# A change to a kernel

A Trainium2 kernel in raw Bass. Each change is traced through the code before it is run; then its result is given, and at the end why.

## The inputs

From the reference program:

~~~python
D_MODEL = 1024
BATCH = 1
SEQ = 256
DEPTH = 4
N_MIXERS = 3
BLK = 128
D_FF = 2816
PLE_DIM = 256
LN_EPS = 1e-5
ROPE_THETA = 10000.0
DEEPNORM_ALPHA = (2 * DEPTH) ** 0.25
DEEPNORM_BETA = (8 * DEPTH) ** -0.25
SB_HEADS = 16
SB_HEAD_DIM = 64
SWA_Q_HEADS = 16
SWA_KV_HEADS = 2
SWA_HEAD_DIM = 64
SWA_WINDOW = 128
DIL_HEADS = 16
DIL_HEAD_DIM = 64
DIL_GROUPS = ((128, 1), (512, 4), (2048, 16))
N_SB = (DEPTH + 2) // 3
N_SWA = (DEPTH + 1) // 3
N_DIL = DEPTH // 3
NEG_INF = -1e30
kernel_name = 'hybrid_interleaved_sb_swa_dilated_macaron'
_drawn_inputs = setup_inputs
def setup_inputs(seed: int = 0) -> dict:
    key = jax.random.key(seed)
    ks = jax.random.split(key, 18)
    f32 = jnp.float32
    def nrm(k, shape, scale):
        return jax.random.normal(k, shape, f32) * scale
    sb_w = SB_HEADS * SB_HEAD_DIM
    swa_in = (SWA_Q_HEADS + 2 * SWA_KV_HEADS) * SWA_HEAD_DIM
    swa_w = SWA_Q_HEADS * SWA_HEAD_DIM
    dil_in = len(DIL_GROUPS) * 3 * DIL_HEADS * DIL_HEAD_DIM
    dil_w = DIL_HEADS * DIL_HEAD_DIM
    return {
        'x': nrm(ks[0], (BATCH, SEQ, D_MODEL), 1.0),
        'p': nrm(ks[1], (DEPTH, BATCH, SEQ, PLE_DIM), 1.0),
        'ffn1_w_in': nrm(ks[2], (DEPTH, D_MODEL, 2 * D_FF), D_MODEL ** -0.5),
        'ffn1_w_out': nrm(ks[3], (DEPTH, D_FF, D_MODEL), D_FF ** -0.5 * DEEPNORM_BETA),
        'ffn2_w_in': nrm(ks[4], (DEPTH, D_MODEL, 2 * D_FF), D_MODEL ** -0.5),
        'ffn2_w_out': nrm(ks[5], (DEPTH, D_FF, D_MODEL), D_FF ** -0.5 * DEEPNORM_BETA),
        'ln_g': 1.0 + nrm(ks[6], (DEPTH, 3, D_MODEL), 0.02),
        'ln_b': nrm(ks[7], (DEPTH, 3, D_MODEL), 0.02),
        'sb_w_in': nrm(ks[8], (N_SB, D_MODEL, 3 * sb_w), D_MODEL ** -0.5),
        'sb_w_out': nrm(ks[9], (N_SB, sb_w, D_MODEL), sb_w ** -0.5 * DEEPNORM_BETA),
        'swa_w_in': nrm(ks[10], (N_SWA, D_MODEL, swa_in), D_MODEL ** -0.5),
        'swa_sinks': nrm(ks[11], (N_SWA, SWA_Q_HEADS), 0.5),
        'swa_w_out': nrm(ks[12], (N_SWA, swa_w, D_MODEL), swa_w ** -0.5 * DEEPNORM_BETA),
        'dil_w_in': nrm(ks[13], (N_DIL, D_MODEL, dil_in), D_MODEL ** -0.5),
        'dil_w_out': nrm(ks[14], (N_DIL, dil_w, D_MODEL), dil_w ** -0.5 * DEEPNORM_BETA),
        'ple_w_proj': nrm(ks[15], (DEPTH, PLE_DIM, D_MODEL), PLE_DIM ** -0.5),
        'ple_w_gate': nrm(ks[16], (DEPTH, D_MODEL, D_MODEL), D_MODEL ** -0.5),
    }
def setup_inputs(seed=0):
    import zlib
    import numpy as np
    out = dict(_drawn_inputs(seed))
    spreads = {}
    factors = {'swa_sinks': 24.833}
    for name, (base, spread) in spreads.items():
        noise = np.random.default_rng([zlib.crc32(name.encode()), seed]).standard_normal(out[name].shape)
        drawn = base * np.exp(spread * noise) if base else spread * noise
        out[name] = __import__('jax').numpy.asarray(drawn.astype(out[name].dtype))
    for name, factor in factors.items():
        out[name] = (out[name] * factor).astype(out[name].dtype)
    return out
~~~

## The kernel

This version passes the check below. Parts that the changes do not touch are left out, as marked.

~~~python
from contextlib import ExitStack
import concourse.bass as bass
from concourse import mybir
F32 = mybir.dt.float32
F32R = mybir.dt.float32r
I32 = mybir.dt.int32
AX = mybir.AxisListType
ALU = mybir.AluOpType
ACT = mybir.ActivationFunctionType
P = 128
D = 1024
S = 256
NT = S // P
# ... lines 14 to 16 left out
HD = 64
# ... lines 18 to 31 left out
DIL = ((128, 1), (512, 4), (2048, 16))
NG = len(DIL)
DW = 3 * P
CLS = 4
CW = S // CLS
CONST = {}
_at = 0
for _name, _n in (("ident", P), ("lower", P), ("ones", P), ("kill", 2 * P), ("swa", 3 * P),
                  ("dil", 2 * DW), ("cq", 64), ("rq", 128), ("ck", 64), ("rk", 128),
# ... lines 41 to 44 left out
def mixer_of(l):
    return ("sb", "swa", "dil")[l % 3]
class Signal:
    def __init__(self, sem):
        self.sem, self.place = sem, {}
    def note(self, *key):
        self.place[key] = len(self.place) + 1
    def at(self, *key):
        return self.place[key]
def steps_of(l):
    kind = mixer_of(l)
# ... lines 56 to 58 left out
    for hh in range(2):
        if kind == "dil":
            steps += [(what, hh, g) for g in range(NG) for what in "qk"] + [("v", hh, g) for g in range(NG)]
# ... lines 62 to 64 left out
def bank_of(kind, what, hh, g=0):
    if kind == "dil":
        return {"q": 6 if (hh, g) == (1, 0) else 0, "k": 2, "v": (6, 0, 2)[g]}[what]
    if kind == "swa":
        return {"q": 2 * hh, "kv": 4}[what]
    return 2 * hh
# ... lines 71 to 82 left out
def build_program(nc, A, out):
    ctx = ExitStack()
    with ctx:
# ... lines 86 to 116 left out
        qT = part(NG * 4 * S).rearrange("p (g c s) -> p g c s", g=NG, c=4)
        kT = part(NG * 4 * S).rearrange("p (g c s) -> p g c s", g=NG, c=4)
        vv = part(NG * NT * BLK).rearrange("p (g t n) -> p g t n", g=NG, t=NT)
# ... lines 120 to 127 left out
        o = part(4 * S).rearrange("p (c t m) -> p c t m", c=4, t=NT)
# ... lines 129 to 134 left out
        q1t = qT[:, 2].rearrange("p c s -> p (c s)").rearrange("p (t n) -> p t n", t=NT)
        kvt = kT[:, 1:3].rearrange("p g c s -> p (g c s)")[:, 0:NT * 256].rearrange("p (t n) -> p t n", t=NT)
# ... lines 137 to 139 left out
        sw = pair_buffer(qT)
        ssp = pair_buffer(kT)
        sa = pair_buffer(vv)
        sph, spl = (v.rearrange("p c t m -> p (c t m)").rearrange("p (b h n) -> p b h n", b=2, h=2) for v in (hth[:, 0:6], htl[:, 0:6]))
        ps = ctx.enter_context(nc.psum_tensor("ps", [P, 8, BLK], F32))
# ... lines 145 to 147 left out
        def sb_o(h):
            return ps[:, h // 2, h % 2 * S:(h % 2 + 1) * S]
        sb_oall = ps[:, 0:2, :].rearrange("p b (c t m) -> p (b c) t m", c=2, t=NT)
        vst = vv[:, 1:3].rearrange("p g t n -> p (g t) n")
        def by_class(of):
            return of.rearrange("p k t m -> p k (t m)").rearrange("p k (w r) -> p k r w", r=CLS)
        def classes(of):
            return of.rearrange("p k t m -> p k (t m)").rearrange("p k (r w) -> p k r w", r=CLS)
        def dil_o():
            return ps[:, 2:4, :].rearrange("p b (c r w) -> p (b c) r w", c=2, r=CLS)
        def swa_tile(t):
            return slice(t * P, (1 + 2 * t) * P)
        def swa_keys(t, sink):
            return slice(t * (P + 1), t * (P + 1) + (t + 1) * P + sink)
# ... lines 162 to 165 left out
        def y_bank(i, t, c):
            kind, l = stages[i][0:2]
            if kind == "mix" and mixer_of(l) != "dil":
                return (4 if c else {"sb": 2, "swa": 0}[mixer_of(l)]) + t
            return 4 + 2 * t + c
        def x_bank(i, t, c):
            after_swa = i and stages[i - 1][0] == "mix" and mixer_of(stages[i - 1][1]) == "swa"
# ... lines 173 to 177 left out
        def signal(name):
            return Signal(ctx.enter_context(nc.semaphore(name)))
        def semaphore(name):
# ... lines 181 to 184 left out
        w_used = semaphore("w_used")
        x_landed = [semaphore(f"x_landed{t}") for t in range(NT)]
        i_landed = semaphore("i_landed")
        c_landed = semaphore("c_landed")
        g_landed = semaphore("g_landed")
        b_landed = semaphore("b_landed")
        p_landed = semaphore("p_landed")
        stored = [semaphore(f"stored{t}") for t in range(NT)]
        acc_ready = signal("acc_ready")
        t_ready = signal("t_ready")
        th_done = signal("th_done")
        tl_done = signal("tl_done")
        gs_done = signal("gs_done")
        silu_done = signal("silu_done")
        h_done = signal("h_done")
        x_new = signal("x_new")
        mean_done = signal("mean_done")
        xn_done = signal("xn_done")
        xph_done = signal("xph_done")
        xpl_done = signal("xpl_done")
        ssq_done = signal("ssq_done")
# ... lines 206 to 211 stand in the diff
        eT_done = signal("eT_done")
        ln_done = signal("ln_done")
        sp_done = signal("sp_done")
        cum_done = signal("cum_done")
        a_done = signal("a_done")
        o_done = signal("o_done")
        sig_done = signal("sig_done")
        own_act = semaphore("own_act")
        own_dve = semaphore("own_dve")
        mh_done = semaphore("mh_done")
        masks_done = semaphore("masks_done")
        stages = []
        u = 0
        for l in range(DEPTH):
            for kind in ("ffn1", "mix", "ffn2", "ple"):
                n = {"ffn1": 66, "ffn2": 66, "ple": 10, "mix": 8 + sum(units_of(s[0]) for s in steps_of(l) if s[0] != "attn")}[kind]
                stages.append((kind, l, len(stages), u, n))
                u += n
        UNITS = u
        NST = len(stages)
        ends = {}
        scaled = set()
        def note_stream(key, i):
            for t in range(NT):
                for c in range(2):
                    t_ready.note(key, i, t, c), th_done.note(key, i, t, c), tl_done.note(key, i, t, c)
        note_stream("x", 0)
        for kind, l, i, u0, n in stages:
            if kind in ("ffn1", "ffn2"):
                for j in range(NJ + 1):
                    own = 2 if j else 4
                    ends["gate", i, j] = u0 + ffn_base(j) + own
                    ends["up", i, j] = u0 + ffn_base(j) + 2 * own
                    silu_done.note(i, j), h_done.note(i, j)
                    th_done.note("h", i, j), tl_done.note("h", i, j)
                    if j:
                        gs_done.note(i, j)
                    else:
                        t_ready.note("h", i)
            elif kind == "mix":
                at = u0
                for what, hh, g in steps_of(l):
                    if what != "attn":
                        at += units_of(what)
                        ends[what, i, hh, g] = at
                        if what != "v" and mixer_of(l) == "sb":
                            for part in range(2):
                                ends[what, i, hh, g, part] = at - 2 + 2 * part
                                tok_done.note(what, i, hh, g, part)
                            if what == "q":
                                scaled.update(range(at - 4, at))
                        elif what != "v":
                            tok_done.note(what, i, hh, g)
# ... lines 265 to 270 stand in the diff
                            for s in range(STEPS):
                                acc_ready.note("z", i, hh, s), s_done.note(i, hh, s), e_done.note(i, hh, s), p_done.note(i, hh, s)
                                t_ready.note("e", i, hh, s), eT_done.note(i, hh, s)
                            acc_ready.note("o", i, hh)
                            if hh == 0:
                                xph_done.note(i), xpl_done.note(i)
                    else:
                        for h in range(PAIRS):
                            for one in (ln_done, sp_done, cum_done, a_done):
                                one.note(i, hh, h)
                            acc_ready.note("z", i, hh, h)
                        acc_ready.note("o", i, hh)
                if mixer_of(l) == "swa":
                    t_ready.note("kv", i, 0, 0), t_ready.note("q", i, 0, 0)
                    acc_ready.note("q", i)
                    for s in range(STEPS):
                        if s == STEPS - 1:
                            acc_ready.note("o", i, 0)
                        acc_ready.note("z", i, s), s_done.note(i, s), e_done.note(i, s), p_done.note(i, s)
                        t_ready.note("e", i, s), eT_done.note(i, s)
                        if s == 1:
                            t_ready.note("q", i, 1, 0)
                    acc_ready.note("o", i, 1)
                else:
                    o_done.note(i)
                for c in range(2):
                    th_done.note("o", i, c), tl_done.note("o", i, c)
            else:
                ends["gate", i] = u0 + 8
                t_ready.note("p", i), th_done.note("p", i), tl_done.note("p", i), acc_ready.note("gate", i)
                for t in range(NT):
                    sig_done.note(i, t)
            ends["y", i] = u0 + n
            acc_ready.note("y", i, 0), acc_ready.note("y", i, 1)
            for t in range(NT):
                x_new.note(i, t, 0), x_new.note(i, t, 1)
                if kind != "ple":
                    mean_done.note(i, t), xn_done.note(i, t), ssq_done.note(i, t), rstd_done.note(i, t)
# ... lines 309 to 317 left out
        def _(sp):
# ... lines 319 to 362 left out
            for kind, l, i, u0, n in stages:
# ... lines 364 to 368 left out
                elif kind == "mix":
                    name = mixer_of(l)
# ... lines 371 to 386 left out
                    if name != "dil":
# ... lines 388 to 416 left out
        def _(act):
            st = {"u": 0, "own": 0}
            def own(ins):
                st["own"] += 1
                ins.then_inc(own_act, 1)
                act.wait_ge(own_act, st["own"])
            def split(n=1):
                for _ in range(n):
# ... lines 425 to 429 left out
                    if u >= RING:
                        act.wait_ge(w_used, u - RING + 1)
                    act.activation(wh[:, u % RING, :], raw[:, u % RAWS, :], ACT.Copy,
                                   scale=HD ** -0.5 if u in scaled else 1.0).then_inc(hi_done, 1)
            def stream_t(key, i, t):
                for c in range(2):
                    wait(act, t_ready, key, i, t, c)
                    act.activation(xh[:, 4 * c:4 * c + 4, t, :], ps[:, x_bank(i, t, c), :].rearrange("p (k m) -> p k m", m=P),
                                   ACT.Copy).then_inc(th_done.sem, 1)
            def hidden_t(i):
                act.wait_ge(t_ready.sem, t_ready.at("h", i))
                for t in range(NT):
                    ins = act.activation(hth[:, 0:4, t, :], ps[:, 4 + t, :].rearrange("p (c m) -> p c m", m=P), ACT.Copy)
                ins.then_inc(th_done.sem, 1)
            def hidden_hi(i, j):
                act.wait_ge(h_done.sem, h_done.at(i, j))
                act.activation(hth[:, h_slot(j):h_slot(j) + 2].rearrange("p c t m -> p c (t m)"), hs, ACT.Copy).then_inc(th_done.sem, 1)
            def silu(i, j):
# ... lines 448 to 450 left out
                else:
                    act.wait_ge(w_used, ends["gate", i, 0])
# ... lines 453 to 455 left out
            def to(u0, n):
                split(u0 + n - st["u"])
# ... lines 458 to 469 left out
            def boundary(kind, i):
                if kind == "ple":
                    split(1)
                    act.wait_ge(w_used, ends["gate", i])
# ... lines 474 to 481 left out
            def copy_t(kind, i, what, hh, g):
                wait(act, t_ready, what, i, hh, g)
                n = 2 if what == "kv" else 4
                dst = kT[:, g] if what != "q" else qT[:, hh if kind == "swa" else g]
                pair = head_bank(kind, what, hh)
                for t in range(NT):
                    if kind == "dil" and (what, g) != ("k", 0):
                        ins = act.activation(dst.rearrange("p c (r w) -> p c r w", r=CLS)[:, :, :, t * CW // NT:(t + 1) * CW // NT],
                                             ps[:, pair + t, :].rearrange("p (c w r) -> p c r w", c=4, r=CLS), ACT.Copy)
                    else:
                        ins = act.activation(dst[:, 0:n, t * P:(t + 1) * P],
                                             ps[:, pair + t, 0:n * P].rearrange("p (c m) -> p c m", m=P), ACT.Copy)
                ins.then_inc(th_done.sem, 1)
            def dil(i, u0):
                def exps(hh, s):
                    act.wait_ge(s_done.sem, s_done.at(i, hh, s))
                    for m in range(2):
                        n = 2 * s + m
# ... lines 500 to 505 stand in the diff
                def out_half(hh):
                    act.wait_ge(acc_ready.sem, acc_ready.at("o", i, hh))
                    if hh == 0:
                        act.activation(by_class(o), dil_o(), ACT.Copy).then_inc(o_done.sem, 1)
                    else:
                        act.activation(by_class(xh[:, 4:8]), dil_o(), ACT.Copy).then_inc(th_done.sem, 1)
                for hh in range(2):
                    b = 36 * hh
                    late = None
                    for g in range(NG):
                        for what in "qk":
                            b += 4
                            to(u0, b + 3)
                            if late:
                                copy_t("dil", i, *late)
                            to(u0, b + 4)
                            late = what, hh, g
                            if late == ("q", 0, 2):
                                wait(act, tl_done, "x", i, 1, 1)
                                act.activation(classes(hth), by_class(xh), ACT.Copy).then_inc(xph_done.sem, 1)
                    to(u0, b + 7)
                    copy_t("dil", i, *late)
                    to(u0, b + 8)
                    exps(hh, 0)
# ... lines 530 to 547 stand in the diff
                    act.wait_ge(s_done.sem, s_done.at(i, s))
                    for m in range(2):
                        for t in range(NT):
                            w, n = swa_keys(t, 1), 4 * s + 2 * m + t
                            ins = act.activation(ssc[:, s % 3, m, w], ssc[:, s % 3, m, w], ACT.Exp, bias=nmx[:, 0, n:n + 1], scale=-1.0,
                                                 accum_out=nmx[:, 1, n:n + 1])
                    ins.then_inc(e_done.sem, 1)
                def evacuate(s):
                    act.wait_ge(t_ready.sem, t_ready.at("e", i, s))
                    act.activation(eT[:, s % 2], ps[:, 6:8, 0:3 * P], ACT.Copy).then_inc(eT_done.sem, 1)
                def half_out(hh):
                    act.wait_ge(w_used, ends["q", i, 1, 0])
                    act.wait_ge(acc_ready.sem, acc_ready.at("o", i, hh))
                    act.activation(xh[:, 4 * hh:4 * hh + 4], swa_o(hh), ACT.Copy).then_inc(th_done.sem, 1)
                to(u0, 10)
                copy_t("swa", i, "kv", 0, 0)
                to(u0, 12)
                copy_t("swa", i, "q", 0, 0)
                to(u0, 14)
# ... lines 567 to 580 left out
            def half0_out(i):
                act.wait_ge(w_used, ends["y", i] - 8)
                wait(act, o_done, i)
                act.activation(xh[:, 0:4], o, ACT.Copy).then_inc(th_done.sem, 1)
            def sb(i, u0):
                def logs(hh, h):
# ... lines 587 to 590 left out
                    own(act.activation(w, zpair(h), ACT.Abs))
                    own(act.activation(w, w, ACT.Exp, scale=-1.0))
# ... lines 593 to 596 left out
                for hh in range(2):
# ... lines 598 to 615 left out
                    if hh == 0:
                        act.activation(o, sb_oall, ACT.Copy).then_inc(o_done.sem, 1)
                    else:
                        act.activation(xh[:, 4:8], sb_oall, ACT.Copy).then_inc(th_done.sem, 1)
            def ple(i):
                split(2)
                wait(act, t_ready, "p", i)
                act.activation(pth[:], ps[:, 0, :].rearrange("p (c t m) -> p c t m", c=2, t=NT), ACT.Copy).then_inc(th_done.sem, 1)
# ... lines 624 to 633 left out
            for kind, l, i, u0, n in stages:
                assert st["u"] == u0 + LEAD, (kind, st["u"], u0)
                if i == 1:
                    act.wait_ge(c_landed, 16)
                    act.wait_ge(p_landed, 16)
                    act.activation(ident_r[:], ident, ACT.Copy).then_inc(masks_done, 1)
                    act.activation(lower_r[:], const("lower"), ACT.Copy).then_inc(masks_done, 1)
                    act.activation(ones_r[:], const("ones"), ACT.Copy).then_inc(masks_done, 1)
                    act.activation(kill_r[:], const("kill").rearrange("p (b q) -> p b q", b=2), ACT.Copy).then_inc(masks_done, 1)
# ... lines 643 to 645 left out
                elif kind == "mix":
                    if mixer_of(l) == "sb":
# ... lines 648 to 650 left out
                    {"sb": sb, "swa": swa, "dil": dil}[mixer_of(l)](i, u0)
# ... lines 652 to 660 left out
        def _(dve):
            st = {"u": 0, "own": 0}
            def own(ins):
                st["own"] += 1
                ins.then_inc(own_dve, 1)
                dve.wait_ge(own_dve, st["own"])
            def split(n=1):
                for _ in range(n):
# ... lines 669 to 673 left out
                    if u in scaled:
                        ins = dve.scalar_tensor_tensor(wl[:, u % RING, :], raw[:, u % RAWS, :], HD ** -0.5, wh[:, u % RING, :].bitcast(F32),
# ... lines 676 to 690 left out
            def hidden_lo(i, j):
                dve.wait_ge(th_done.sem, th_done.at("h", i, j))
                at = slice(h_slot(j), h_slot(j) + 2)
                dve.tensor_tensor(htl[:, at].rearrange("p c t m -> p c (t m)"), hs, hth[:, at].rearrange("p c t m -> p c (t m)").bitcast(F32),
                                  ALU.subtract).then_inc(tl_done.sem, 1)
            def gate_sum(i, j):
                dve.wait_ge(w_used, ends["gate", i, j])
                dve.tensor_reduce(gs, ps[:, 0:2, :].rearrange("p c (r n) -> p c n r", r=2), AX.X, ALU.add).then_inc(gs_done.sem, 1)
            def hidden(i, j):
                dve.wait_ge(w_used, ends["up", i, j])
                if j:
                    own(dve.tensor_reduce(us, ps[:, 2:4, :].rearrange("p c (r n) -> p c n r", r=2), AX.X, ALU.add))
# ... lines 703 to 709 left out
            def to(u0, n):
                split(u0 + n - st["u"])
# ... lines 712 to 725 left out
            def y_wait(kind, i, t, c):
                if t == 0:
                    wait(dve, acc_ready, "y", i, c)
                else:
                    dve.wait_ge(w_used, ends["y", i] - (0 if c else 1 if kind == "ple" else 2))
            def residual(kind, i, t, c):
                y_wait(kind, i, t, c)
                h = slice(c * BLK, (c + 1) * BLK)
                return dve.scalar_tensor_tensor(x[:, t, h], x[:, t, h], ALPHA, ps[:, y_bank(i, t, c), :], ALU.mult, ALU.add,
                                                accum_out=rsum[:, t, c:c + 1])
            def center(i, t, ins):
                own(ins)
# ... lines 738 to 744 left out
            def scale(i, t):
                wait(dve, xn_done, i, t)
                wait(dve, rstd_done, i, t)
                for c in range(2):
                    h = slice(c * BLK, (c + 1) * BLK)
                    dve.scalar_tensor_tensor(x[:, t, h], xn[:, t, h], rstd[:, t, :], gb[:, 1, h], ALU.mult,
                                             ALU.add).then_inc(x_new.sem, 1)
            def embed(i, t):
                for c in range(2):
# ... lines 754 to 756 left out
                    h = slice(c * BLK, (c + 1) * BLK)
                    own(dve.tensor_tensor(eg[:, t, h], eg[:, t, h], ps[:, 2 * t + c, :], ALU.mult))
# ... lines 759 to 777 left out
            def rotate(dst, bank, n, cs, t):
                c = const(cs[0])[:, t * 32:(t + 1) * 32].unsqueeze(1).broadcast_to((P, 2 * n, 32))
                r = const(cs[1])[:, t * HD:(t + 1) * HD].rearrange("p (w d) -> p w d", w=2).unsqueeze(1).broadcast_to((P, n, 2, 32))
                v = ps[:, bank, 0:n * HD]
                dve.tensor_tensor(ra[:, 0:n * HD].rearrange("p (g d) -> p g d", d=32), v.rearrange("p (g d) -> p g d", d=32), c, ALU.mult)
                own(dve.tensor_tensor(rb[:, 0:n * HD].rearrange("p (h w d) -> p h w d", w=2, d=32),
                                      v.rearrange("p (h w d) -> p h w d", w=2, d=32)[:, :, ::-1, :], r, ALU.mult))
                for d in dst:
                    ins = dve.tensor_tensor(d, ra[:, 0:n * HD].rearrange("p (h d) -> p h d", d=HD),
                                            rb[:, 0:n * HD].rearrange("p (h d) -> p h d", d=HD), ALU.add)
                own(ins)
                return ins
            def tokens(kind, what, i, hh, g):
                dve.wait_ge(w_used, ends[what, i, hh, g])
                pair = bank_of(kind, what, hh, g)
                if what in ("q", "k", "kv"):
                    for t in range(NT):
                        if what == "kv":
                            d = kvt[:, t, :].rearrange("p (h w d) -> p h w d", h=2, w=2)
                            rotate([d[:, :, 0, :], d[:, :, 1, :]], pair + t, 2, ("ck", "rk"), t)
                        else:
                            rotate([qk[:, t, :].rearrange("p (h d) -> p h d", d=HD)], pair + t, 8,
                                   ("cq", "rq") if what == "q" else ("ck", "rk"), t)
                    dve.sem_inc(tok_done.sem, 1)
                if what == "v" and g == 0:
# ... lines 803 to 812 stand in the diff
            def dil(i, u0):
                def scores(hh, s):
                    dve.wait_ge(acc_ready.sem, acc_ready.at("z", i, hh, s))
                    if s >= 3:
                        dve.wait_ge(t_ready.sem, t_ready.at("e", i, hh, s - 3))
                    mask = const("dil")[:, s % NT * DW:(s % NT + 1) * DW]
                    for m in range(2):
                        n = 2 * s + m
                        ins = dve.tensor_tensor_reduce(dsc[:, s % 3, m], ps[:, 4 + 2 * (s % 2) + m, 0:DW], mask, -1.0, -NEG, ALU.add, ALU.min,
                                                       nmx[:, 0, n:n + 1])
                    ins.then_inc(s_done.sem, 1)
                def normalize(hh, s):
                    dve.wait_ge(e_done.sem, e_done.at(i, hh, s))
                    own(dve.reciprocal(nmx[:, 3, 2 * s:2 * s + 2], nmx[:, 1, 2 * s:2 * s + 2]))
                    for m in range(2):
                        ins = dve.tensor_scalar(dsc[:, s % 3, m], dsc[:, s % 3, m], nmx[:, 3, 2 * s + m:2 * s + m + 1], None, ALU.mult)
                    ins.then_inc(p_done.sem, 1)
                for hh in range(2):
                    b = 36 * hh
                    for g in range(NG):
                        for what in "qk":
                            b += 4
                            to(u0, b + 4)
                            tokens("dil", what, i, hh, g)
                            if (what, hh, g) == ("q", 0, 2):
                                dve.tensor_copy(classes(htl), by_class(xl)).then_inc(xpl_done.sem, 1)
                    to(u0, b + 8)
                    tokens("dil", "v", i, hh, 0)
                    scores(hh, 0)
                    to(u0, b + 10)
                    scores(hh, 1)
                    to(u0, b + 12)
                    tokens("dil", "v", i, hh, 1)
                    normalize(hh, 0)
                    scores(hh, 2)
# ... lines 848 to 855 stand in the diff
                    scores(hh, 4)
                    for s in range(3, STEPS):
# ... lines 858 to 865 stand in the diff
                def scores(s):
                    dve.wait_ge(acc_ready.sem, acc_ready.at("z", i, s))
                    if s >= 3:
                        dve.wait_ge(t_ready.sem, t_ready.at("e", i, s - 3))
                    dve.tensor_copy(ssc[:, s % 3, :, P:SW:2 * P + 1], nsink[:, 2 * s:2 * s + 2].unsqueeze(2).broadcast_to((P, 2, NT)))
                    for m in range(2):
                        for t in range(NT):
                            n = 4 * s + 2 * m + t
                            ins = dve.tensor_tensor_reduce(ssc[:, s % 3, m, swa_keys(t, 0)], ps[:, swa_z(s) + m, swa_tile(t)],
                                                           const("swa")[:, swa_tile(t)], -1.0, nsink[:, 2 * s + m:2 * s + m + 1],
                                                           ALU.add, ALU.min, nmx[:, 0, n:n + 1])
                    ins.then_inc(s_done.sem, 1)
                def normalize(s):
                    dve.wait_ge(e_done.sem, e_done.at(i, s))
                    own(dve.reciprocal(nmx[:, 3, 4 * s:4 * s + 4], nmx[:, 1, 4 * s:4 * s + 4]))
                    for t in range(NT):
                        p_ = ssc[:, s % 3, :, swa_keys(t, 0)]
                        ins = dve.tensor_tensor(p_, p_, nmx[:, 3, 4 * s + t:4 * s + 4:2].unsqueeze(2).broadcast_to((P, 2, (t + 1) * P)),
                                                ALU.mult)
                    ins.then_inc(p_done.sem, 1)
                def second_q(t):
                    if t == 0:
                        dve.wait_ge(acc_ready.sem, acc_ready.at("q", i))
                    else:
                        dve.wait_ge(w_used, ends["q", i, 1, 0])
                    rotate([q1t[:, t, :].rearrange("p (h d) -> p h d", d=HD)], bank_of("swa", "q", 1) + t, 8, ("cq", "rq"), t)
# ... lines 892 to 896 left out
                tokens("swa", "kv", i, 0, 0)
                to(u0, 10)
                tokens("swa", "q", i, 0, 0)
# ... lines 900 to 921 left out
            def sb(i, u0):
                def soft(hh, h):
                    dve.wait_ge(ln_done.sem, ln_done.at(i, hh, h))
                    own(dve.scalar_tensor_tensor(ssp[:, h % 2], zpair(h), 0.0, sw[:, h % 2], ALU.max, ALU.add))
                    own(dve.tensor_copy(sph[:, h % 2], ssp[:, h % 2]))
                    dve.tensor_tensor(spl[:, h % 2], ssp[:, h % 2], sph[:, h % 2].bitcast(F32), ALU.subtract).then_inc(sp_done.sem, 1)
                def summed(what, hh, part):
                    dve.wait_ge(w_used, ends[what, i, hh, 0, part])
                    bank = part_bank(what, hh, part)
                    dst = (qT if what == "q" else kT)[:, 0, 2 * part:2 * part + 2, :]
                    dve.tensor_reduce(dst, ps[:, bank:bank + 2, :].rearrange("p c (r n) -> p c n r", r=2), AX.X, ALU.add).then_inc(tok_done.sem, 1)
                to(u0, 10)
                tokens("sb", "v", i, 0, 0)
# ... lines 935 to 942 left out
                for hh in range(2):
# ... lines 944 to 954 left out
                    if hh == 1:
                        tokens("sb", "v", i, 1, 0)
# ... lines 957 to 976 left out
            for kind, l, i, u0, n in stages:
                assert st["u"] == u0 + LEAD, (kind, st["u"], u0)
                if i == 1:
                    dve.wait_ge(c_landed, 16)
                    dve.wait_ge(p_landed, 16)
                    own(dve.tensor_scalar(nsink[:], const("sink"), -1.0, None, ALU.mult))
                if kind in ("ffn1", "ffn2"):
                    ffn(i, u0)
                elif kind == "mix":
                    {"sb": sb, "swa": swa, "dil": dil}[mixer_of(l)](i, u0)
# ... lines 987 to 992 left out
        def _(pe):
# ... lines 994 to 1000 left out
            def unit(u, t, bank, chunk0, ncol, ah, al, start, stop):
                nk = UW // ncol
                for k in range(nk):
                    ins = three(ps[:, bank, 0:ncol], ah[:, chunk0 + k, t, :], al[:, chunk0 + k, t, :], u, k, ncol,
# ... lines 1005 to 1008 left out
            def run(items, by_tile, y=(), before=None):
                u = st["u"]
                st["u"] += len(items)
                if by_tile:
                    for t in range(NT):
                        for n, it in enumerate(items):
# ... lines 1015 to 1019 left out
                            if t == NT - 1:
                                ins.then_inc(w_used, 1)
                            elif n in y:
                                ins.then_inc(acc_ready.sem, 1)
                else:
                    for n, it in enumerate(items):
# ... lines 1026 to 1030 left out
                        ins.then_inc(w_used, 1)
            def transposes(src, n, bank, t, at=0):
                for c in range(n):
                    ins = pe.transpose(ps[:, bank + c // 4, (c % 4) * P:(c % 4 + 1) * P], src[:, at + c * P:at + (c + 1) * P], ident)
# ... lines 1035 to 1049 left out
            def col_items(pair, ncol, ah=xh, al=xl):
                nk = UW // ncol
                n = 8 // nk
                return [lambda t, m=m: (pair + t, m * nk, ncol, ah, al, m == 0, m == n - 1) for m in range(n)]
# ... lines 1054 to 1074 left out
            def by_column(half, bank):
# ... lines 1076 to 1078 left out
                for c in range(2):
                    for k in range(4):
# ... lines 1081 to 1083 left out
                        if n == 0:
                            pe.matmul(ps[:, bank + c, :], w_h, x_hl, start=True, stop=False)
                            pe.matmul(ps[:, bank + c, 0:SUB], w_l, x_h, start=False, stop=False)
                        else:
                            pe.matmul(ps[:, bank + c, 0:SUB], w_l, x_h, start=False, stop=False)
                            ins = pe.matmul(ps[:, bank + c, :], w_h, x_hl, start=False, stop=n == 7)
                ins.then_inc(w_used, 1)
# ... lines 1091 to 1119 left out
            def head_t(kind, i, what, hh, g):
                wait(pe, tok_done, what, i, hh, g)
                pair = head_bank(kind, what, hh)
                src = kvt if what == "kv" else q1t if (kind, hh) == ("swa", 1) else qk
                for t in range(NT):
                    ins = transposes(src[:, t, :], 2 if what == "kv" else 4, pair + t, t)
                ins.then_inc(t_ready.sem, 1)
            def swa(i):
                def z(s):
                    if s > 1:
                        pe.wait_ge(s_done.sem, s_done.at(i, s - (1 if s > 2 else 2)))
                    for t in range(NT):
                        for m in range(2):
                            pb = slice(HD * m, HD * (m + 1))
                            ins = pe.matmul(ps[:, swa_z(s) + m, swa_tile(t)], qT[pb, s // PAIRS, s % PAIRS, t * P:(t + 1) * P],
                                            kT[pb, 0, s // PAIRS, 0:(t + 1) * P], start=True, stop=True)
# ... lines 1136 to 1147 left out
                def av(s):
                    pe.wait_ge(eT_done.sem, eT_done.at(i, s))
                    hh = s // PAIRS
                    d = slice(hh * HD, (hh + 1) * HD)
                    for kb in range(2):
                        for m in range(2):
                            out_ = swa_o(hh)[HD * m:HD * (m + 1), s % PAIRS, kb:NT, :]
# ... lines 1155 to 1158 left out
                q1 = col_items(bank_of("swa", "q", 1), BLK)
                y = y_items(8, xh, xl, banks=lambda t, c: y_bank(i, t, c))
                q0 = col_items(bank_of("swa", "q", 0), BLK)
                run(col_items(bank_of("swa", "kv", 0), 256) + q0[0:2], True, before=opening(i, 1))
                run(q0[2:3], False)
                pe.wait_ge(v_done.sem, v_done.at(i, 0, 0))
# ... lines 1165 to 1180 left out
                    if s:
                        av(s - 1)
                    if s == 1:
                        head_t("swa", i, "q", 1, 0)
                    if s == 5:
                        pe.wait_ge(tl_done.sem, tl_done.at("o", i, 0))
                        run([y[0]], False)
                    if s == 6:
                        run([y[2]], False)
                pe.wait_ge(s_done.sem, s_done.at(i, STEPS - 1))
                run([y[1]], False)
                av(STEPS - 1)
                run([y[3]], False)
                pe.wait_ge(tl_done.sem, tl_done.at("o", i, 1))
                run([y[4], y[6], y[5], y[7]], True, y=(1, 3), before=closing(i))
            def dil(i):
                def z(hh, s):
                    if s >= 2:
# ... lines 1199 to 1215 stand in the diff
                    if s:
                        pe.wait_ge(eT_done.sem, eT_done.at(i, hh, s - 1))
                    for m in range(2):
                        ins = transposes(dsc[:, s % 3, m], 3, m, s % NT)
                    ins.then_inc(t_ready.sem, 1)
                def av(hh, s):
                    pe.wait_ge(eT_done.sem, eT_done.at(i, hh, s))
                    c, t = s // NT, s % NT
                    for kb in range(2):
                        for m in range(2):
                            d = slice((2 * c + m) * HD, (2 * c + m + 1) * HD)
                            out_ = ps[HD * m:HD * (m + 1), 2 + c // 2, c % 2 * S + t * P:c % 2 * S + (t + 1) * P]
                            pe.matmul(out_, vv[:, 0, kb, d], eT[:, s % 2, m, kb * P:(kb + 1) * P], start=kb == 0, stop=kb == 1)
                    for r in range(2):
                        for m in range(2):
                            d = slice((2 * c + m) * HD, (2 * c + m + 1) * HD)
                            at = c % 2 * S + t * P + r * CW
                            out_ = ps[HD * m:HD * (m + 1), 2 + c // 2, at:at + CW]
                            ins = pe.matmul(out_, vst[:, 2 * t + r, d], eT[:, s % 2, m, S + r * CW:S + (r + 1) * CW], start=False,
# ... lines 1235 to 1237 left out
                for hh in range(2):
                    copied = pending = None
                    for g in range(NG):
                        for what in "qk":
                            items = col_items(bank_of("dil", what, hh, g), BLK)
# ... lines 1243 to 1245 left out
                            else:
# ... lines 1247 to 1253 left out
                                head_t("dil", i, *pending)
                                copied = pending[0], i, pending[1], pending[2]
                                run(items[3:4], False)
                            pending = what, hh, g
                    v0, v1, v2 = (col_items(bank_of("dil", "v", hh, g), BLK, *((hth, htl) if g else (xh, xl))) for g in range(NG))
                    if hh == 1:
                        pe.wait_ge(tok_done.sem, tok_done.at("q", i, 1, 0))
                    run(v0[0:3], False)
                    pe.wait_ge(th_done.sem, th_done.at(*copied))
                    head_t("dil", i, *pending)
                    run(v0[3:4], False)
                    pe.wait_ge(th_done.sem, th_done.at(pending[0], i, pending[1], pending[2]))
                    z(hh, 0)
                    pe.wait_ge(tok_done.sem, tok_done.at("q", i, hh, 2))
                    pe.wait_ge(xph_done.sem, xph_done.at(i))
                    pe.wait_ge(xpl_done.sem, xpl_done.at(i))
                    run(v1[0:2], False)
                    pe.wait_ge(v_done.sem, v_done.at(i, hh, 0))
                    z(hh, 1)
                    run(v1[2:4], False)
                    z(hh, 2)
# ... lines 1275 to 1285 stand in the diff
                            z(hh, s + 2)
                        tr(hh, s)
                        av(hh, s - 1)
                        if s == 6:
                            pe.wait_ge(s_done.sem, s_done.at(i, hh, STEPS - 1))
                            if hh == 0:
                                q0 = col_items(bank_of("dil", "q", 1, 0), BLK)
                                run(q0[0:1], False)
                            else:
                                pe.wait_ge(tl_done.sem, tl_done.at("o", i, 0))
                                run(y[0:1], False)
                        if s == 7:
                            run(q0[1:3] if hh == 0 else y[1:3], False)
                    av(hh, STEPS - 1).then_inc(acc_ready.sem, 1)
                    run(q0[3:4] if hh == 0 else y[3:4], False)
                pe.wait_ge(tl_done.sem, tl_done.at("o", i, 1))
                run([y[4], y[6], y[5], y[7]], True, y=(1, 3), before=closing(i))
            def sb(i):
                def z(hh, h):
                    for m in range(2):
                        pb = slice(HD * m, HD * (m + 1))
                        q, k = qT[pb, 0, h, :], kT[pb, 0, h, :]
                        pe.matmul(zpair(h)[:, m, 0:S], k[:, 0:P], q, start=True, stop=False)
                        pe.matmul(zpair(h)[:, m, S:S + P], k[:, P:S], q[:, P:S], start=False, stop=False)
# ... lines 1310 to 1323 left out
                def av(hh, h):
                    pe.wait_ge(a_done.sem, a_done.at(i, hh, h))
                    for m in range(2):
                        a = sa[:, h % 2, m, :]
                        c = slice((2 * h + m) * HD, (2 * h + m + 1) * HD)
                        out_ = sb_o(h)[HD * m:HD * (m + 1), :]
                        pe.matmul(out_, vv[:, 0, 0, c], a[:, 0:S], start=True, stop=False)
                        ins = pe.matmul(out_[:, P:S], vv[:, 0, 1, c], a[:, S:S + P], start=False, stop=True)
                    return ins
                y = y_items(8, xh, xl, banks=lambda t, c: y_bank(i, t, c))
                for hh in range(2):
                    v = col_items(bank_of("sb", "v", hh), BLK)
                    if hh == 0:
# ... lines 1337 to 1340 left out
                        pe.wait_ge(v_done.sem, v_done.at(i, 0, 0))
# ... lines 1342 to 1361 left out
                    pe.wait_ge(v_done.sem, v_done.at(i, hh, 0))
# ... lines 1363 to 1401 left out
            for kind, l, i, u0, n in stages:
# ... lines 1403 to 1407 left out
                elif kind == "mix":
                    {"sb": sb, "swa": swa, "dil": dil}[mixer_of(l)](i)
                else:
                    ple(l, i)
def constants():
# ... lines 1413 to 1423 left out
    key = np.arange(S)[None, :]
# ... lines 1425 to 1427 left out
    own = CLS * np.arange(CW)
    masks = []
    for tile in range(NT):
        rows = []
        for r in range(2):
            mine = own + 2 * tile + r
            groups = ((0, np.arange(S)), (1 + r, mine), (2 - r, mine))
            cols = []
            for g, keys in groups:
                window, step = DIL[g]
                d = mine[:, None] - keys[None, :]
# ... lines 1439 to 1441 left out
    put("dil", np.concatenate(masks, 1))
    pos = np.arange(S, dtype=np.float32)
    inv = np.float32(10000.0) ** (-np.arange(0, HD, 2, dtype=np.float32) / np.float32(HD))
    ang = (pos[:, None] * inv[None, :]).astype(np.float32)
    c, s = np.cos(ang), np.sin(ang)
    rows = lambda m: np.concatenate([m[0:P], m[P:S]], 1)
    for name, m in (("cq", c * HD ** -0.5), ("rq", np.concatenate([-s, s], 1) * HD ** -0.5), ("ck", c), ("rk", np.concatenate([-s, s], 1))):
# ... lines 1449 to 1452 left out
def kernel(**inputs):
# ... lines 1454 to 1464 left out
    out = nc.dram_tensor("out_dram", (1, S, D), F32, kind="ExternalOutput").ap()
# ... lines 1466 to 1468 left out
~~~

## The check

Each version is built for the chip and then run in the instruction-level simulator with its race detector on. The run must end, and the outputs must be finite and agree with the reference within bounds. A version can fail by a data race, a semaphore race, a deadlock, NaN or inf, wrong values, a read of memory that it has not written, or a refusal by the build. The simulator fills memory that was never written with NaN and refuses most reads of bytes that still belong to an earlier tile.

## Change 1, to the kernel above

~~~diff
--- before.py
+++ after.py
@@ -206,6 +206,7 @@
         rstd_done = signal("rstd_done")
         tok_done = signal("tok_done")
         v_done = signal("v_done")
+        v_second = signal("v_second")
         s_done = signal("s_done")
         e_done = signal("e_done")
         p_done = signal("p_done")
@@ -265,6 +266,8 @@
                             th_done.note(what, i, hh, g)
                         if what in ("v", "kv"):
                             v_done.note(i, hh, g)
+                            if mixer_of(l) == "dil" and g:
+                                v_second.note(i, hh, g)
                         if mixer_of(l) == "dil" and what != "v":
                             t_ready.note(what, i, hh, g)
                         if (mixer_of(l), what, g) == ("dil", "v", NG - 1):
@@ -500,6 +503,10 @@
                         ins = act.activation(dsc[:, s % 3, m], dsc[:, s % 3, m], ACT.Exp, bias=nmx[:, 0, n:n + 1], scale=-1.0,
                                              accum_out=nmx[:, 1, n:n + 1])
                     ins.then_inc(e_done.sem, 1)
+                def second_class(hh, g):
+                    act.wait_ge(w_used, ends["v", i, hh, g])
+                    pair, at = bank_of("dil", "v", hh, g), CW * (2 - g)
+                    act.activation(vst[at:at + CW, 1:CLS:2, :], ps[CW:P, pair:pair + 2, :], ACT.Copy).then_inc(v_second.sem, 1)
                 def evacuate(hh, s):
                     act.wait_ge(t_ready.sem, t_ready.at("e", i, hh, s))
                     act.activation(eT[:, s % 2], ps[:, 0:2, 0:DW], ACT.Copy).then_inc(eT_done.sem, 1)
@@ -530,18 +537,20 @@
                     to(u0, b + 10)
                     exps(hh, 1)
                     to(u0, b + 14)
+                    second_class(hh, 1)
                     evacuate(hh, 0)
                     exps(hh, 2)
                     to(u0, b + 16)
                     if hh == 1:
                         half0_out(i)
+                    second_class(hh, 2)
                     evacuate(hh, 1)
                     for s in range(2, STEPS):
                         if s + 1 < STEPS:
                             exps(hh, s + 1)
                         evacuate(hh, s)
-                        if 3 <= s <= 6:
-                            to(u0, b + 14 + s)
+                        if s >= 6:
+                            to(u0, b + 6 + 2 * s)
                     out_half(hh)
             def swa(i, u0):
                 def exps(s):
@@ -803,10 +812,8 @@
                     ins = dve.tensor_copy(vv[:, 0, :, :], ps[:, pair:pair + 2, :])
                     ins.then_inc(v_done.sem, 1)
                 elif what == "v":
-                    for r in range(2):
-                        at = r if g == 1 else 1 - r
-                        ins = dve.tensor_copy(vst[at * CW:(at + 1) * CW, r:CLS:2, :], ps[r * CW:(r + 1) * CW, pair:pair + 2, :])
-                    ins.then_inc(v_done.sem, 1)
+                    at = CW * (g - 1)
+                    dve.tensor_copy(vst[at:at + CW, 0:CLS:2, :], ps[0:CW, pair:pair + 2, :]).then_inc(v_done.sem, 1)
                 if what == "kv":
                     ins = dve.tensor_copy(vv[:, 0, :, 0:P], ps[:, pair:pair + 2, P:2 * P])
                     ins.then_inc(v_done.sem, 1)
@@ -848,8 +855,8 @@
                     to(u0, b + 14)
                     normalize(hh, 1)
                     to(u0, b + 16)
+                    tokens("dil", "v", i, hh, 2)
                     normalize(hh, 2)
-                    tokens("dil", "v", i, hh, 2)
                     if hh == 1:
                         half0_out(i)
                     scores(hh, 3)
@@ -858,8 +865,8 @@
                         normalize(hh, s)
                         if s + 2 < STEPS:
                             scores(hh, s + 2)
-                        if s >= 4:
-                            to(u0, b + 13 + s)
+                        if s >= 6:
+                            to(u0, b + 6 + 2 * s)
                 dve.wait_ge(th_done.sem, th_done.at("o", i, 1))
                 dve.tensor_tensor(by_class(xl[:, 4:8]), dil_o(), by_class(xh[:, 4:8]).bitcast(F32), ALU.subtract).then_inc(tl_done.sem, 1)
             def swa(i, u0):
@@ -1199,17 +1206,15 @@
                         pe.wait_ge(s_done.sem, s_done.at(i, hh, s - 2))
                     c, t = s // NT, s % NT
                     bank = 4 + 2 * (s % 2)
-                    for m in range(2):
-                        pb = slice(HD * m, HD * (m + 1))
-                        pe.matmul(ps[:, bank + m, 0:S], qT[pb, 0, c, t * P:(t + 1) * P], kT[pb, 0, c, :], start=True, stop=True)
-                    for g in (1, 2):
+                    for g in range(NG):
                         for r in range(2):
                             own = slice((2 * t + r) * CW, (2 * t + r + 1) * CW)
-                            at = S + CW * ((g - 1) ^ r)
+                            keys = own if g else slice(0, S)
+                            at = S + CW * ((g - 1) ^ r) if g else 0
                             for m in range(2):
                                 pb = slice(HD * m, HD * (m + 1))
-                                ins = pe.matmul(ps[r * CW:(r + 1) * CW, bank + m, at:at + CW], qT[pb, g, c, own], kT[pb, g, c, own],
-                                                start=True, stop=True)
+                                ins = pe.matmul(ps[r * CW:(r + 1) * CW, bank + m, at:at + keys.stop - keys.start], qT[pb, g, c, own],
+                                                kT[pb, g, c, keys], start=True, stop=True)
                     ins.then_inc(acc_ready.sem, 1)
                 def tr(hh, s):
                     pe.wait_ge(p_done.sem, p_done.at(i, hh, s))
@@ -1275,11 +1280,13 @@
                     pe.wait_ge(tok_done.sem, tok_done.at("k", i, hh, 2))
                     run(v2[0:2], False)
                     pe.wait_ge(v_done.sem, v_done.at(i, hh, 1))
+                    pe.wait_ge(v_second.sem, v_second.at(i, hh, 1))
                     tr(hh, 0)
                     run(v2[2:4], False)
                     z(hh, 3)
                     tr(hh, 1)
                     pe.wait_ge(v_done.sem, v_done.at(i, hh, 2))
+                    pe.wait_ge(v_second.sem, v_second.at(i, hh, 2))
                     av(hh, 0)
                     for s in range(2, STEPS):
                         if s + 2 < STEPS:
~~~

### Trace

1. The hunks, in order.
 - `v_second = signal("v_second")`: one new semaphore.
 - Notes `v_second` at `(i, hh, g)` for dil v with g = 1, 2.
 - New ACT function `second_class`: waits `w_used`, reads `ps[CW:P, pair:pair+2]`, writes `vst[at:at+CW, 1:CLS:2]`, increments `v_second`.
 - ACT calls it after `to(u0, b + 14)` and before `evacuate(hh, 1)`; the splits b+17..b+20 move to s = 6 and 7.
 - DVE `tokens`: only r = 0 of `vst` is copied, from partitions 0..63.
 - DVE: `tokens("dil","v",i,hh,2)` moves before `normalize(hh, 2)`.
 - DVE: the late splits move to s >= 6.
 - PE `z`: group 0 is split by r into two 64-column matmuls per m.
 - PE: two waits on `v_second`, before `tr(hh, 0)` and before `av(hh, 0)`.

2. Are the `v_second` places right? Notes follow `steps_of`: for each hh, `("v", hh, g)` for g = 0, 1, 2. The places are (0,1)=1, (0,2)=2, (1,1)=3, (1,2)=4. ACT calls are hh 0: g 1, g 2; hh 1: g 1, g 2, one increment each. Only l = 2 is dil at DEPTH 4. `v_done` keeps one increment per v token: the old loop incremented after its last copy, the new copy increments itself. One engine produces each count and the waits are thresholds that only rise. Counts agree.

3. Are the `vst` bytes the same? Old r = 0: at = 0 for g 1 and 1 for g 2, so rows 0 or 64; new DVE `CW * (g - 1)` gives 0 and 64. Old r = 1: at = 1 for g 1 and 0 for g 2; new ACT `CW * (2 - g)` gives 64 and 0. Slots `0:CLS:2` are {0, 2}, `1:CLS:2` are {1, 3}; sources are partitions 0..63 and 64..127. The four writes cover all 128 partitions of the four slots exactly once, with no byte shared between ACT and DVE. Shape on both sides is 64 x 2 x 512. ACT may read PSUM and write SBUF, and starts 0 and 64 are quadrant starts. The dtype of `vst` is the one written before.

4. ACT and DVE now read the same PSUM banks at the same time. Is that a bank conflict? v g 1 is in banks 0 and 1, v g 2 in banks 2 and 3. DVE reads partitions 0..63 (quadrants 0, 1), ACT reads 64..127 (quadrants 2, 3). The Trainium skill's PSUM page states that collision is per bank and 32-partition quadrant, and that different quadrants of one bank were measured clean. No shared quadrant, so no collision between them.

5. Can PE overwrite those banks early? Banks 0 and 1 are next written by `tr(hh, 0)` (`transposes(dsc..., 3, m, ...)`, m = 0, 1). Just before it stand waits on `v_done` (hh,1) and `v_second` (hh,1). Between v1 and there, PE runs z(1) in 6..7, z(2) in 4..5 and v2[0:2] in 2..3. Banks 2 and 3 are next written by the `av` calls, the first of them `av(hh, 0)`, behind `v_done` (hh,2) and `v_second` (hh,2); z(3) uses 6..7 and `tr(hh, 1)` 0..1. Closed by those added waits.

6. Does ACT read before the product is complete? `act.wait_ge(w_used, ends["v", i, hh, g])` is the count after the fourth v item, whose increment rides on the last matmul of tile 1; matmuls complete in program order per the Trainium skill's TensorE page. Both banks are written by then.

7. Does ACT's write overtake an earlier reader of `vst`? For hh 1 the last readers are `av(0, 7)` matmuls, issued before v1 of hh 1 on PE; the `w_used` wait for v1 of hh 1 therefore covers them. For hh 0 the readers of the earlier mixers are behind whole stages; PE order again covers their matmuls. Readers of the new bytes: `av` takes `vst[:, 2*t + r, d]` on all partitions, first at `av(hh, 0)` after both g = 2 waits, and the g = 1 waits stand earlier on PE.

8. Is there a cycle at the first placement? ACT, after `exps(hh,1)` and `to(b+14)`, waits for v1 (b+8 units). PE reaches v1[2:4] after `v_done` (hh,0) and z(1), which need DVE's first v copy and no later ACT step. DVE then does v1's copy, waits e_done(0) (already given by `exps(hh, 0)`), normalizes and scores 2. PE: v2[0:2] needs units up to b+10, split by both engines; then `tr(0)` needs v_second 1 and p_done 0, both reachable. ACT's `evacuate(0)` follows. No cycle.

9. And at the second? ACT waits for v2 (b+12 units) before `evacuate(1)`. PE runs v2[2:4] directly after `tr(0)`, then z(3) on s_done(1), `tr(1)` on eT_done(0) and p_done(1), then waits v_second (hh,2). ACT needs only v2's units, not anything after `tr(1)`. For hh 1, `half0_out` waits `ends["y"] - 8`, which is u0+72 = b+12 with b = 60, the same count. DVE's moved v2 copy also waits only b+12; `normalize(2)` needs e_done(2), from ACT's `exps(hh,2)`, which precedes `to(b+16)`. DVE's `to(b+16)` needs ACT's `hi_done` there, after `evacuate(0)` and `exps(2)`; scores(2) precedes it on DVE. No cycle.

10. Do the later splits starve PE? Both engines now split b+17, b+18 at s = 6 and b+19, b+20 at s = 7; the end count b+20 is as before, so the stage assertion holds. PE at s = 6 and 7 and after `av(7)` uses items b+12..b+15, covered by `to(b+16)`. The next four, k0 of hh 1 or y[4..7], come after that. At hh 0 the end is 24+20 = 44, and `to(u0, 43)` of hh 1 gives a negative count, an empty range, as before.

11. Do the split waits close a loop? DVE at s = 6 waits ACT's unit after `evacuate(6)`, which needs p_done(6), incremented earlier on DVE. DVE at s = 7 waits ACT after `evacuate(7)`, which needs `normalize(7)`, also earlier on DVE. e_done(7) comes from `exps(7)` in ACT's s = 6 trip before its split. The ring wait `w_used >= u - RING + 1` sits later in PE progress than before, so it demands no more. The value of RING is left out, yet the later position only relaxes it.

12. Does the new `z` compute the same? q group 0 is stored in class order, since `copy_t` excludes only ("k", 0). For r = 0, 1, `own` is columns (2t+r)*64..+64, together the old t*P..(t+1)*P. t = 1, r = 1: columns 192..255 go to partitions 64..127. Keys are `slice(0, 256)`, output 0..255. For g 1, 2 the offset is 256 + 64*((g-1)^r), length 64, as before. `if g else 0` covers the whole expression for `at`. Row tile m writes only bank+m, so no two row tiles share a bank. All have start=True and no accumulation, and start clears bits, not data. `ins` ends at g 2, r 1, m 1, the last matmul.

13. Weighing: no fault is found. The riskiest new access is ACT's read of banks 0..1 and 2..3 beside DVE's; it closes on the quadrant split, and against PE on `pe.wait_ge(v_second.sem, v_second.at(i, hh, 1))` and its g = 2 twin. The forecast is a pass; the residual risk is a stricter bank check.

Verdict before the run: it passes the check (chance of passing: 90 in 100).

### Result

The version passed the check. It also gave the right result on a Trainium2 chip.

## Why change 1 passed

A near version failed with a data race:

~~~text
PsumBankConflict: PSUM bank conflict (core 0): PE WRITE(ps) and the earlier Activation READ(ps) both use PSUM bank 0, partitions 64-95, and nothing orders them: the earlier instruction is Activation instruction #713 and engine PE is only synchronized with Activation instructions through #710.
Prior Instruction I-3488 : ACT Activation wait:S[w_used]>=432 out=[dt.float32@arena_set+1040640:[[16140, 64], [1024, 2], [1, 512]]] in=[dt.float32@ps_set+262144:[[4096, 64], [1, 1024]], 0, 1, 0] func=ActivationFunctionType.Copy  update:S[v_second]++1
[cut]
~~~

From that version to this one:

~~~diff
--- before.py
+++ after.py
@@ -1281,4 +1281,5 @@
                     run(v2[0:2], False)
                     pe.wait_ge(v_done.sem, v_done.at(i, hh, 1))
+                    pe.wait_ge(v_second.sem, v_second.at(i, hh, 1))
                     tr(hh, 0)
                     run(v2[2:4], False)
~~~

The riskiest place is PSUM banks 0 and 1 after the g = 1 v product. They used to have one reader: DVE copied both halves, so the wait on `v_done` at `(i, hh, 1)` protected PE's next write. Now ACT's `second_class` reads `ps[CW:P, pair:pair + 2, :]` separately and increments only `v_second`.

PE's `tr(hh, 0)` then transposes into banks 0 and 1. Its other waits do not cover that read. `v_done` and `p_done` both come from DVE, and the ACT work that DVE builds on by then, `exps(hh, 0)` and the splits up to `to(u0, b + 12)`, is issued by ACT before `second_class(hh, 1)`. The line `pe.wait_ge(v_second.sem, v_second.at(i, hh, 1))` supplies the missing order.

The near version lacks only that line. Its message names an ACT read with `update:S[v_second]++1`, #713, against a PE write of bank 0, partitions 64-95, with PE synchronized only through #710. The PE instruction is cut; it is likely the first transpose of `tr(hh, 0)`.

The deciding rule comes from the message and agrees with the PSUM skill page: two engines' accesses to one bank and quadrant must be ordered. By the same page, ACT and DVE reading different quadrants of one bank is legal, and the passing chip run agrees. The near version on a chip: not run.

The trace in hindsight. The forecast was right. Step 5 decided it, by naming the new wait before `tr(hh, 0)`; step 4 closed the ACT and DVE reads by quadrant.

Step 5 has false words: "Between v1 and there, PE runs z(1) in 6..7". `z(hh, 1)` is issued between `run(v1[0:2], False)` and `run(v1[2:4], False)`; after v1 come only z(2) and v2[0:2]. The conclusion stands. The other recounted numbers hold: v ends at b+4, b+8, b+12; 72 = 60 + 12; 44 = 24 + 20.

Step 6 rested on left-out lines of `run`, and step 11 on an unseen RING value and unseen split waits. The result settles step 13's doubt about "a stricter bank check" and shows no deadlock.

To carry over. When part of a PSUM read moves to a second engine, check that the next writer of those banks is ordered after that engine's read as well, since the old reader's semaphore no longer covers it unless the old reader waited for that read before its increment.
